# A change to a kernel

A Trainium2 kernel in Tile for eight cores. Each change is traced through the code before it is run; then its result is given, and at the end why.

## The reference

~~~python
import jax, jax.numpy as jnp
from jax import lax
import numpy as np
D_MODEL = 1024
BATCH = 1
SEQ = 2048
DEPTH = 1
GLA_HEADS = 4
GLA_WIDTH = 512
GLA_DV = GLA_WIDTH // GLA_HEADS
GLA_DK = GLA_DV // 2
GLA_KEY = GLA_HEADS * GLA_DK
GATE_RANK = 16
GATE_NORMALIZER = 16.0
GLA_CHUNK = 64
SG_GROUPS = 4
SG_WIDTH = 512
SG_CH = SG_WIDTH // SG_GROUPS
SG_CHUNK = 128
MIX_WIDTH = GLA_WIDTH + SG_WIDTH
D_FF = -(-8 * D_MODEL // (3 * 256)) * 256
NORM_EPS = 1e-5
W_Q = GLA_KEY
W_K = GLA_KEY
W_V = GLA_WIDTH
W_GLR = GATE_RANK
W_GOUT = GLA_WIDTH
W_SU = SG_WIDTH
W_SV = SG_WIDTH
IN_COLS = W_Q + W_K + W_V + W_GLR + W_GOUT + W_SU + W_SV
SPLITS = (W_Q,
          W_Q + W_K,
          W_Q + W_K + W_V,
          W_Q + W_K + W_V + W_GLR,
          W_Q + W_K + W_V + W_GLR + W_GOUT,
          W_Q + W_K + W_V + W_GLR + W_GOUT + W_SU)
kernel_name = "gla_sgu_parallel_hybrid_block"
def rms_norm(x, w):
    xf = x.astype(jnp.float32)
    y = xf * lax.rsqrt(jnp.mean(xf * xf, axis=-1, keepdims=True) + NORM_EPS)
    return (y * w.astype(jnp.float32)).astype(x.dtype)
def layer_norm(x, w, b):
    xf = x.astype(jnp.float32)
    mu = jnp.mean(xf, axis=-1, keepdims=True)
    var = jnp.mean(jnp.square(xf - mu), axis=-1, keepdims=True)
    y = (xf - mu) * lax.rsqrt(var + NORM_EPS)
    return (y * w.astype(jnp.float32) + b.astype(jnp.float32)).astype(x.dtype)
def gla_chunked(q, k, v, log_a):
    B, T, H, DK = q.shape
    DV = v.shape[-1]
    C = GLA_CHUNK
    N = T // C
    def blk(t):
        return t.reshape(B, N, C, H, t.shape[-1])
    q, k, v, log_a = blk(q), blk(k), blk(v), blk(log_a)
    b = jnp.cumsum(log_a, axis=2)
    b_last = b[:, :, -1:]
    q_dec = q * jnp.exp(b)
    k_inv = k * jnp.exp(-b)
    k_end = k * jnp.exp(b_last - b)
    scores = jnp.einsum('bnihd,bnjhd->bnhij', q_dec, k_inv)
    causal = jnp.tril(jnp.ones((C, C), dtype=bool))
    scores = jnp.where(causal, scores, jnp.zeros((), scores.dtype))
    o_intra = jnp.einsum('bnhij,bnjhe->bnihe', scores, v)
    u = jnp.einsum('bnjhd,bnjhe->nbhde', k_end, v)
    decay = jnp.moveaxis(jnp.exp(b_last[:, :, 0]), 1, 0)
    def step(state, inp):
        d, un = inp
        return d[..., None] * state + un, state
    s0 = jnp.zeros((B, H, DK, DV), q.dtype)
    _, s_prev = lax.scan(step, s0, (decay, u))
    o_inter = jnp.einsum('bnihd,nbhde->bnihe', q_dec, s_prev)
    return (o_intra + o_inter).reshape(B, T, H, DV)
def spatial_gate(u, v, ln_w, ln_b, w_s, b_s):
    B, T, G, Cc = v.shape
    N = T // SG_CHUNK
    v = layer_norm(v, ln_w, ln_b).reshape(B, N, SG_CHUNK, G, Cc)
    causal = jnp.tril(jnp.ones((SG_CHUNK, SG_CHUNK), dtype=bool))
    w = jnp.where(causal, w_s, jnp.zeros((), w_s.dtype))
    mixed = jnp.einsum('gts,bnsgc->bntgc', w, v) + jnp.transpose(b_s)[None, None, :, :, None]
    return u * mixed.reshape(B, T, G, Cc)
def setup_float32(seed: int = 0) -> dict:
    key = jax.random.key(0)
    ks = jax.random.split(key, 20)
    f32 = jnp.float32
    def nrm(k, shape, scale):
        return jax.random.normal(k, shape, f32) * scale
    return {
        "x": jax.random.normal(ks[0], (BATCH, SEQ, D_MODEL), f32),
        "norm1_w": 1.0 + nrm(ks[1], (DEPTH, D_MODEL), 0.02),
        "w_in": nrm(ks[2], (DEPTH, D_MODEL, IN_COLS), D_MODEL ** -0.5),
        "w_gate_up": nrm(ks[3], (DEPTH, GATE_RANK, GLA_KEY), GATE_RANK ** -0.5),
        "b_gate_up": nrm(ks[4], (DEPTH, GLA_KEY), 0.1),
        "gla_norm_w": 1.0 + nrm(ks[5], (DEPTH, GLA_DV), 0.02),
        "sg_ln_w": 1.0 + nrm(ks[6], (DEPTH, SG_GROUPS, SG_CH), 0.02),
        "sg_ln_b": nrm(ks[7], (DEPTH, SG_GROUPS, SG_CH), 0.02),
        "sg_w_s": nrm(ks[8], (DEPTH, SG_GROUPS, SG_CHUNK, SG_CHUNK), SG_CHUNK ** -0.5),
        "sg_b_s": 1.0 + nrm(ks[9], (DEPTH, SG_GROUPS, SG_CHUNK), 0.02),
        "w_out": nrm(ks[10], (DEPTH, MIX_WIDTH, D_MODEL), MIX_WIDTH ** -0.5),
        "norm2_w": 1.0 + nrm(ks[11], (DEPTH, D_MODEL), 0.02),
        "w_ffn_gate": nrm(ks[12], (DEPTH, D_MODEL, D_FF), D_MODEL ** -0.5),
        "w_ffn_up": nrm(ks[13], (DEPTH, D_MODEL, D_FF), D_MODEL ** -0.5),
        "w_ffn_down": nrm(ks[14], (DEPTH, D_FF, D_MODEL), D_FF ** -0.5),
        "final_norm_w": 1.0 + nrm(ks[15], (D_MODEL,), 0.02),
    }
def reference_float32(x, norm1_w, w_in, w_gate_up, b_gate_up, gla_norm_w, sg_ln_w, sg_ln_b,
              sg_w_s, sg_b_s, w_out, norm2_w, w_ffn_gate, w_ffn_up, w_ffn_down,
              final_norm_w):
    B, T, _ = x.shape
    f32 = jnp.float32
    h = x
    for l in range(DEPTH):
        n = rms_norm(h, norm1_w[l])
        z = jnp.einsum('btd,dc->btc', n, w_in[l])
        q, k, v, g_lr, g_out, su, sv = jnp.split(z, SPLITS, axis=-1)
        qh = q.reshape(B, T, GLA_HEADS, GLA_DK).astype(f32) * (GLA_DK ** -0.5)
        kh = k.reshape(B, T, GLA_HEADS, GLA_DK).astype(f32)
        vh = v.reshape(B, T, GLA_HEADS, GLA_DV).astype(f32)
        gk = jnp.einsum('btr,rk->btk', g_lr, w_gate_up[l]) + b_gate_up[l]
        log_a = (jax.nn.log_sigmoid(gk.astype(f32)) / GATE_NORMALIZER).reshape(B, T, GLA_HEADS, GLA_DK)
        o = gla_chunked(qh, kh, vh, log_a)
        o = rms_norm(o, gla_norm_w[l]) * jax.nn.silu(g_out.reshape(B, T, GLA_HEADS, GLA_DV).astype(f32))
        o_gla = o.reshape(B, T, GLA_WIDTH).astype(x.dtype)
        su = jax.nn.gelu(su, approximate=False).reshape(B, T, SG_GROUPS, SG_CH)
        sv = jax.nn.gelu(sv, approximate=False).reshape(B, T, SG_GROUPS, SG_CH)
        o_sg = spatial_gate(su, sv, sg_ln_w[l], sg_ln_b[l], sg_w_s[l], sg_b_s[l]).reshape(B, T, SG_WIDTH)
        mix = jnp.concatenate([o_gla, o_sg], axis=-1)
        h = h + jnp.einsum('btc,cd->btd', mix, w_out[l])
        n2 = rms_norm(h, norm2_w[l])
        a = jnp.einsum('btd,df->btf', n2, w_ffn_gate[l])
        bu = jnp.einsum('btd,df->btf', n2, w_ffn_up[l])
        h = h + jnp.einsum('btf,fd->btd', jax.nn.silu(a) * bu, w_ffn_down[l])
    return rms_norm(h, final_norm_w)
_first_inputs = setup_float32
def setup_float32(seed=0):
    import zlib
    import numpy as np
    out = dict(_first_inputs(seed))
    spreads = {}
    factors = {'b_gate_up': 3.391,
     'gla_norm_w': 6.367,
     'sg_ln_w': 8.0,
     'sg_ln_b': 8.0,
     'sg_b_s': 7.039,
     'norm2_w': 4.461,
     'final_norm_w': 2.863}
    for name, (base, spread) in spreads.items():
        noise = np.random.default_rng([zlib.crc32(name.encode()), seed]).standard_normal(out[name].shape)
        drawn = base * np.exp(spread * noise) if base else spread * noise
        out[name] = __import__('jax').numpy.asarray(drawn.astype(out[name].dtype))
    for name, factor in factors.items():
        out[name] = (out[name] * factor).astype(out[name].dtype)
    return out
_narrow_inputs = setup_float32
def setup_float32(seed=0):
    out = dict(_narrow_inputs(seed))
    wider = {'gla_norm_w': 3.64, 'sg_ln_w': 4.49, 'sg_ln_b': 4.52, 'sg_b_s': 3.78, 'final_norm_w': 3.22}
    for name, times in wider.items():
        mean = out[name].mean()
        out[name] = (mean + times * (out[name] - mean)).astype(out[name].dtype)
    return out
_drawn_inputs = setup_float32
def setup_float32(seed=0):
    import zlib
    import numpy as np
    out = dict(_drawn_inputs(seed))
    spreads = {}
    factors = {}
    for name, (base, spread) in spreads.items():
        noise = np.random.default_rng([zlib.crc32(name.encode()), seed]).standard_normal(out[name].shape)
        drawn = base * np.exp(spread * noise) if base else spread * noise
        out[name] = __import__('jax').numpy.asarray(drawn.astype(out[name].dtype))
    for name, factor in factors.items():
        out[name] = (out[name] * factor).astype(out[name].dtype)
    return out
def setup_inputs():
    return {k: jnp.asarray(v).astype(jnp.bfloat16) for k, v in setup_float32(0).items()}
def reference(**inputs):
    out = reference_float32(**{k: v.astype(jnp.float32) for k, v in inputs.items()})
    return jax.tree.map(lambda v: v.astype(jnp.bfloat16), out)
~~~

## The kernel

This version passes the check below. Parts that the changes do not touch are left out, as marked.

~~~python
import numpy as np
import ml_dtypes
import concourse.bass as bass
import concourse.tile as tile
from concourse import libnrt, mybir
BF = mybir.dt.bfloat16
F32 = mybir.dt.float32
ACT = mybir.ActivationFunctionType
ALU = mybir.AluOpType
ENG = mybir.EngineType
GROUPS = [list(range(8))]
P = 128
KD = 8
T = 256
NT = 2
FF = 2816
NF = FF // P
EPS = 1e-5
def input_shard_spec():
    return {"x": (None, ("core_a", "core_b", "hbm"), None)}
def _bf(a):
    return np.ascontiguousarray(a.astype(ml_dtypes.bfloat16))
def kernel(tc, ins, outs):
# ... lines 24 to 31 left out
    V, S, G, PE = nc.vector, nc.scalar, nc.gpsimd, nc.tensor
# ... lines 33 to 37 left out
    with ExitStack() as es:
# ... lines 39 to 45 left out
        def psum(name, tag="mm", bufs=4, dtype=F32, cols=512):
            return ps.tile([P, cols], dtype, name=name, tag=tag, bufs=bufs)
        def route(arm):
            r = arm.logical % 8
            dst = libnrt.logical_to_physical_core_id(arm.logical - r, arm.node_id_4)
            pa = libnrt.PhysicalAddress.from_phys(dst)
            return r, pa, libnrt.get_dma_mask_from_physical(arm.pa.phys, dst)
        def arrivals(arm):
            base = arm.logical - arm.logical % 8
            dst = arm.pa.phys
            return sum(
                bin(libnrt.get_dma_mask_from_physical(libnrt.logical_to_physical_core_id(base + r, arm.node_id_4), dst)).count("1")
                for r in range(1, 8))
        es.enter_context(tc.manual_schedule(engines={ENG.PE, ENG.SP, ENG.DVE, ENG.Activation, ENG.Pool}))
        warm = cp.tile([P, 512], BF, name="warm")
        V.memset(warm[:], 0.0)
        S.preload_act_table_set("natural_log_exp_and_others")
        ident = cp.tile([P, P], BF, name="ident")
        G.memset(ident[:], 0.0)
        G.affine_select(out=ident[:], in_=ident[:], compare_op=ALU.not_equal, fill=1.0, base=0, pattern=[[-1, P]], channel_multiplier=1)
        urecv = gl.tile([P, 8, 256], BF, name="urecv")
        drecv = gl.tile([P, 8, 2], F32, name="drecv")
        xch_cm = tc.collective(replica_groups=GROUPS, shared_outs=[urecv[:], drecv[:]], sems=2)
        xch = xch_cm.__enter__()
        def small(eng, dst, src):
            eng.dma_start(out=dst, in_=src)
        x_sb = gl.tile([P, NT, 1024], BF, name="x_sb")
        vecw = cp.tile([P, 16], BF, name="vecw")
        wf4 = cp.tile([P, 256], BF, name="wf4")
        vecg = cp.tile([P, P], BF, name="vecg")
        wgu = cp.tile([P, 256], BF, name="wgu")
        glt = gl.tile([P, NT, P], BF, name="glt")
        for z in (wgu, vecg, glt):
            V.memset(z[:], 0.0)
        nc.sync.dma_start(out=x_sb[:, 0, :], in_=x[0, 0:P, :])
        nc.sync.dma_start(out=x_sb[:, 1, :], in_=x[0, P:2 * P, :])
        small(nc.scalar, vecw[:, 0:8], ins["norm1_w"][0, :].rearrange("(p k) -> p k", k=KD))
        wqk = wp.tile([P, KD, 512], BF, name="wqk", tag="wA", bufs=5)
# ... lines 84 to 86 left out
        small(nc.gpsimd, vecg[2:3, :], ins["gla_norm_w"][:, :])
        def win_load(t_, lo, n):
            return nc.sync.dma_start(out=t_, in_=w_in[0, :, lo:lo + n].rearrange("(p k) c -> p k c", k=KD))
        def win_half(t_, lo, n, hf):
            return nc.sync.dma_start(out=t_, in_=w_in[0, :, lo:lo + n].rearrange("(p k) c -> p k c", k=KD)[:, hf * 4:hf * 4 + 4, :])
        def wtile(name, n, tag, bufs):
            return wp.tile([P, KD, n], BF, name=name, tag=tag, bufs=bufs)
# ... lines 94 to 103 left out
        smask = cp.tile([P, P], BF, name="smask")
        ws = cp.tile([P, 4, P], BF, name="ws")
        bs_bc = cp.tile([P, 512], BF, name="bs_bc")
        lnb_bc = cp.tile([P, 512], BF, name="lnb_bc")
        lnw_bc = cp.tile([P, 512], BF, name="lnw_bc")
        rmask = cp.tile([P, 8], F32, name="rmask")
        pid = nc.sync.partition_id()
        small(nc.sync, smask[:], smask_d[:, :])
        small(nc.sync, rmask[:], rank_d[bass.ds(pid, 1), :].broadcast_to([P, 8]))
        epsc = cp.tile([P, 1], F32, name="epsc")
        V.memset(epsc[:], EPS)
        win_load(wsu[:, :, 0:256], 1552, 256)
        small(nc.sync, lnw_bc[:], ins["sg_ln_w"][:, :, :].rearrange("o g c -> o (g c)").broadcast_to([P, 512]))
        small(nc.sync, lnb_bc[:], ins["sg_ln_b"][:, :, :].rearrange("o g c -> o (g c)").broadcast_to([P, 512]))
        small(nc.sync, vecw[:, 8:16], ins["norm2_w"][0, :].rearrange("(p k) -> p k", k=KD))
        for a in range(4):
            small(nc.sync, wf4[a * 32:(a + 1) * 32, :], ins["final_norm_w"][a * 256:(a + 1) * 256].rearrange("(o c) -> o c", o=1).broadcast_to([32, 256]))
        small(nc.sync, ws[:], ins["sg_w_s"][0, :, :, :].rearrange("g t s -> t g s"))
        small(nc.sync, bs_bc[:], ins["sg_b_s"][:, :, :].rearrange("o g t -> o (g t)").broadcast_to([P, 512]))
        mhalf = cp.tile([P, 8], F32, name="mhalf")
        V.memset(mhalf[:], -0.5)
        ones_b = cp.tile([P, P], BF, name="ones_b")
        V.memset(ones_b[:], 1.0)
        ones_c = ones_b[:, 0:1]
        qz = gl.tile([P, 2, 2, T], BF, name="qz")
        V.memset(qz[:], 0.0)
        qgz = gl.tile([P, 2, 2, T], BF, name="qgz")
        V.memset(qgz[:], 0.0)
        def mean_eps(tmp, ss, n, scale):
            V.tensor_scalar(tmp[0:ss.shape[0], 0:n], ss, scale, EPS, ALU.mult, ALU.add)
        def rsq(dst, tmp, n):
            G.tensor_tensor(dst, tmp[0:dst.shape[0], 0:n], mhalf[0:dst.shape[0], 0:n], ALU.pow)
        def rstd_of(dst, ss, n, scale):
            tmp = sp.tile([P, 8], F32, name="ms", tag="ms")
            mean_eps(tmp, ss, n, scale)
            rsq(dst, tmp, n)
        def diag(col):
            hi = sp.tile([P, P], BF, name="dgh", tag="dgh")
            lo = sp.tile([P, P], BF, name="dgl", tag="dgl")
            V.tensor_scalar(hi[:], ident[:], col, None, ALU.mult)
            V.scalar_tensor_tensor(lo[:], ident[:], col, hi[:], ALU.mult, ALU.subtract)
            return hi, lo
        def row_mm(r_ps, t, dg):
            for i, part in enumerate(dg):
                PE.matmul(r_ps[:, t * P:(t + 1) * P], ones_b[:], part[:], start=(i == 0 and t == 0), stop=(i == 1), skip_group_check=True)
        def feat(dst_ps, w, src, c0, j):
            for k in range(KD):
                PE.matmul(dst_ps[:, j * T:(j + 1) * T], w[:, k, c0:c0 + P], src[:, k, :], start=(k == 0), stop=(k == KD - 1))
        def tok(dst_ps, w, src, t):
            for k in range(KD):
                PE.matmul(dst_ps[:], src[:, k, t * P:(t + 1) * P], w[:, k, :], start=(k == 0), stop=(k == KD - 1))
        wm_ps = psum("wm_ps")
        for i in range(5):
            PE.matmul(wm_ps[:], warm[:, 0:P], warm[:], start=True, stop=True)
        vT = cp.tile([P, 32], F32, name="vT")
        V.tensor_copy(vT[:, 0:8], vecw[:, 0:8])
        nT = ap.tile([P, KD, T], BF, name="nT", tag="nT", bufs=1)
        xT = gl.tile([P, KD, T], BF, name="xT")
        ss1 = cp.tile([P, NT], F32, name="ss1")
        rs1 = cp.tile([P, NT], F32, name="rs1")
        pts = []
        for t in range(NT):
            if t == 0:
                pt = [ps.tile([P, 4, P], BF, name="xT_ps", tag="tr", bufs=2) for _ in range(2)]
                where = [(k // 4, k % 4) for k in range(KD)]
            else:
                pt = [ps.tile([P, 4, P], BF, name="xT_ps", tag="o", bufs=2) for _ in range(2)]
                pt.append(ps.tile([P, 4, P], BF, name="xT_ps", tag="mm", bufs=4))
                where = [(0, 0), (0, 1), (0, 2), (0, 3), (1, 0), (1, 1), (2, 0), (2, 1)]
            if t == 1:
                PE.matmul(wm_ps[:], warm[:, 0:P], warm[:], start=True, stop=True)
            for k in range(KD):
                PE.transpose(pt[where[k][0]][:, where[k][1], :], x_sb[:, t, k:1024:KD], ident[:])
            pts.append(pt)
            junk = sp.tile([P, 1024], BF, name="junk", tag="junk", bufs=1)
            S.activation(junk[:], x_sb[:, t, :], ACT.Square, accum_out=ss1[:, t:t + 1])
            if t == 1:
                ms1 = sp.tile([P, 8], F32, name="ms", tag="ms")
            for hf in range(2):
                ksl = slice(hf * 4, hf * 4 + 4)
                if t == 1 and hf == 1:
                    for k in range(4, 6):
# ... lines 186 to 191 left out
                V.tensor_tensor(nT[:, ksl, t * P:(t + 1) * P], pt[hf][:],
                                vT[:, hf * 4:hf * 4 + 4].unsqueeze(2).broadcast_to([P, 4, P]), ALU.mult)
        for hf in range(2):
            S.copy(xT[:, hf * 4:hf * 4 + 4, 0:P], pts[0][hf][:])
# ... lines 196 to 199 left out
        rmb = cp.tile([P, 8], F32, name="rmb")
        zero8 = cp.tile([P, 8], F32, name="zero8")
        V.memset(zero8[:], 0.0)
        glr_ps = psum("glr_ps")
        def k_mm(m, ks, c0, n):
            for k in ks:
                PE.matmul(k_ps[:, m * T + c0:m * T + c0 + n], wqk[:, k, 256 + m * P:256 + (m + 1) * P], nT[:, k, c0:c0 + n],
                          start=(m == 0 and k == 0 and c0 == 0), stop=(k == KD - 1), skip_group_check=True)
        for t in range(NT):
            for m in range(2):
                k_mm(m, range(4), t * P, P)
            for k in range(KD):
                PE.matmul(glr_ps[:, t * 16:(t + 1) * 16], nT[:, k, t * P:(t + 1) * P], wglr[:, k, :], start=(k == 0), stop=(k == KD - 1), skip_group_check=True)
        V.tensor_tensor(glt[:, :, 0:16], glr_ps[:, 0:32].rearrange("p (t c) -> p t c", t=NT), rs1[:].unsqueeze(2).broadcast_to([P, NT, 16]), ALU.mult)
        k_mm(0, range(4, KD), 0, T)
        vg_ps = ps.tile([P, 1024], BF, name="vg_ps", tag="tr", bufs=2)
# ... lines 216 to 218 left out
        glr = gl.tile([P, T], BF, name="glr")
# ... lines 220 to 229 left out
        R1 = gl.tile([P, T], F32, name="R1")
        nTs = gl.tile([P, KD, T], BF, name="nTs")
        R1b = R1[:].unsqueeze(1).broadcast_to([P, 2, T])
        za = gl.tile([P, 2, T], F32, name="za")
        zm = gl.tile([P, 2, T], F32, name="zm", tag="zm", bufs=1)
        B = gl.tile([P, 2, T], F32, name="B")
        bt = gl.tile([P, 3, 2], F32, name="bt")
        DD = gl.tile([P, 3, 2], F32, name="DD")
        ekt = gl.tile([P, 2, T], BF, name="ekt")
        ktot = gl.tile([P, 2, T], BF, name="ktot")
        k_sb = gl.tile([P, 2, T], BF, name="k_sb")
        v_sb = gl.tile([P, NT, 512], BF, name="v_sb")
        for m in range(2):
            S.activation(za[:, m, :], gk[m][:, 0:T], ACT.Abs, bias=vT[:, 8 + m:9 + m])
            V.tensor_scalar(zm[:, m, :], gk[m][:, 0:T], vT[:, 8 + m:9 + m], 0.0, ALU.add, ALU.min)
        for m in range(2):
            S.activation(za[:, m, :], za[:, m, :], ACT.Exp, scale=-1.0)
# ... lines 247 to 251 left out
        V.tensor_copy(R1[:], r1_ps[:, 0:T])
        G.tensor_tensor(nTs[:], nT[:], R1[:].unsqueeze(1).broadcast_to([P, KD, T]), ALU.mult)
        for m in range(2):
            V.tensor_tensor_scan(B[:, m, :], zm[:, m, :], za[:, m, :], 0.0, ALU.add, ALU.subtract)
# ... lines 256 to 258 left out
        dsend = gl.tile([P, 2], F32, name="dsend")
        V.tensor_copy(dsend[:], bt[:, 2, :])
        inc2 = xch.remote_dma_broadcast_einops(drecv[:], dsend[:], remote_sem=xch.sems[0], repeat="R p f -> S p R f")
        V.tensor_tensor(bt[:, 1, :], bt[:, 2, :], bt[:, 0, :], ALU.subtract)
        S.activation(DD[:], bt[:], ACT.Exp)
# ... lines 264 to 268 left out
        for k in range(KD):
            if k == 4:
                kT = gl.tile([P, NT, 256], BF, name="kT")
                kt_ps = ps.tile([P, NT, 256], BF, name="kt_ps", tag="tr", bufs=2)
# ... lines 273 to 277 left out
        Bl = gl.tile([P, 2, 4, 64], F32, name="Bl", tag="zm", bufs=1)
        B4 = B[:].rearrange("p m (c j) -> p m c j", j=64)
        V.tensor_copy(Bl[:, :, 0, :], B4[:, :, 0, :])
        for m in range(2):
            V.tensor_tensor(Bl[:, m, 1:4, :], B4[:, m, 1:4, :], B4[:, m, 0:3, 63:64].broadcast_to([P, 3, 64]), ALU.subtract)
        Bl2 = Bl[:].rearrange("p m c j -> p m (c j)")
        en = gl.tile([P, 2, T], BF, name="en")
        S.activation(en[:], Bl2, ACT.Exp, scale=-1.0 / 16)
        V.tensor_copy(kT[:], kt_ps[:])
        q_sb = gl.tile([P, 2, T], BF, name="q_sb")
# ... lines 288 to 291 left out
        def sv_mm(t, ks):
            for k in ks:
                PE.matmul(sv_pss[t][:], nTs[:, k, t * P:(t + 1) * P], wsv[:, k, :], start=(k == 0), stop=(k == KD - 1))
# ... lines 295 to 302 left out
        u0 = gl.tile([P, 256], F32, name="u0")
        S.copy(u0[:], ut[0][:, 0:256])
        ep = gl.tile([P, 2, T], BF, name="ep")
        S.activation(ep[:], Bl2, ACT.Exp, scale=1.0 / 16)
        V.tensor_scalar(rmb[:], rmask[:], 1e4, -1e4, ALU.mult, ALU.add)
        kinv = gl.tile([P, 2, T], BF, name="kinv")
        V.tensor_tensor(kinv[:], k_sb[:], en[:], ALU.mult)
        usend = gl.tile([P, 256], BF, name="usend")
        for m in range(2):
            ucopy = V.scalar_tensor_tensor(usend[:, m * P:(m + 1) * P], u0[:, m * P:(m + 1) * P], DD[:, 1, m:m + 1], ut[1][:, m * P:(m + 1) * P], ALU.mult, ALU.add)
        kend = gl.tile([P, 4, P], BF, name="kend")
        kv4 = kinv[:].rearrange("p m (t c j) -> p (m t) c j", c=2, j=64)
        ep4 = ep[:].rearrange("p m (t c j) -> p (m t) c j", c=2, j=64)
        G.tensor_copy(kend[:, :, 64:P], kv4[:, :, 1, :])
        inc = xch.remote_dma_broadcast_einops(urecv[:], usend[:], remote_sem=xch.sems[1], repeat="R p f -> S p R f")
        xch.wait_inc(xch.sems[0], inc2, acquire=[drecv[:]])
        Lm = gl.tile([P, 2, 8], F32, name="Lm")
        Lc = gl.tile([P, 2, 8], F32, name="Lc")
        W = gl.tile([P, 2, 8], F32, name="W")
        V.tensor_tensor(Lm[:], drecv[:].rearrange("p r m -> p m r"), rmask[:].unsqueeze(1).broadcast_to([P, 2, 8]), ALU.mult)
        V.tensor_tensor(qz[0:64, 0, :, :], q_sb[0:64, :, :], ep[0:64, :, :], ALU.mult)
        for m in range(2):
            V.tensor_tensor_scan(Lc[:, m, :], Lm[:, m, :], zero8[:], 0.0, ALU.add, ALU.subtract)
        V.tensor_tensor(qz[64:128, 1, :, :], q_sb[64:128, :, :], ep[64:128, :, :], ALU.mult)
        V.scalar_tensor_tensor(Lm[:], Lc[:], -1.0, rmb[:].unsqueeze(1).broadcast_to([P, 2, 8]), ALU.mult, ALU.add)
        for m in range(2):
            S.activation(W[:, m, :], Lm[:, m, :], ACT.Exp, bias=Lc[:, m, 7:8])
        V.tensor_tensor(kend[:, :, 0:64], kv4[:, :, 0, :], ep4[:, :, 0, 63:64].broadcast_to([P, 4, 64]), ALU.mult)
        def decayed_q(h):
            hs = slice(h * 64, h * 64 + 64)
            src = qz[hs, h, :, :].rearrange("p m (t c j) -> p (m t) c j", c=2, j=64)
            dst = qgz[hs, h, :, :].rearrange("p m (t c j) -> p (m t) c j", c=2, j=64)
            G.tensor_copy(dst[:, :, 0, :], src[:, :, 0, :])
            G.tensor_tensor(dst[:, :, 1, :], src[:, :, 1, :], ep4[hs, :, 0, 63:64].broadcast_to([64, 4, 64]), ALU.mult)
        for h in range(2):
            decayed_q(h)
        xch.wait_inc(xch.sems[1], inc, acquire=[urecv[:]])
        xch_cm.__exit__(None, None, None)
        held = win_load(wsu[:, :, 256:512], 1808, 256)
        tc.add_manual_dep(held.ins, ucopy.ins.name, mybir.DependencyInfo(mybir.DependencyClass.Sync, mybir.DependencyReason.DATA))
        wgo = wtile("wgo", 512, "wA", 5)
        win_load(wgo[:], 1040, 512)
        wo = wp.tile([P, KD, 1024], BF, name="wo", tag="wo", bufs=1)
        for hf in (1, 0):
            nc.sync.dma_start(out=wo[:, hf * 4:hf * 4 + 4, :], in_=w_out[0, hf * 512:(hf + 1) * 512, :].rearrange("(k p) c -> p k c", p=P))
        fgroups = [(i * 512, 512) for i in range(5)] + [(2560, 256)]
        wgt, wut = [], []
        for gi, (lo, n) in enumerate(fgroups):
            for w, lst, nm in ((w_g, wgt, "wg"), (w_u, wut, "wu")):
                a = wtile(f"{nm}{gi}", 512, "wB", 6)[:, :, 0:n]
                nc.sync.dma_start(out=a, in_=w[0, :, lo:lo + n].rearrange("(p k) c -> p k c", k=KD))
                lst.append(a)
        wdt = []
        for gi, (lo, n) in enumerate(fgroups):
            d = wp.tile([P, 4, 1024], BF, name=f"wd{gi}", tag="wA", bufs=5) if gi < 5 else wp.tile([P, KD, 1024], BF, name="wd5", tag="wo", bufs=1)
            nc.sync.dma_start(out=d[:, 0:n // P, :], in_=w_d[0, lo:lo + n, :].rearrange("(k p) c -> p k c", p=P))
            wdt.append(d)
        uw = gl.tile([P, 7, 256], BF, name="uw")
        sinb = gl.tile([P, NT, 256], BF, name="sinb")
        for m, E in ((1, G), (0, V)):
            E.tensor_tensor(uw[:, :, m * P:(m + 1) * P], urecv[:, 0:7, m * P:(m + 1) * P], W[:, m, 0:7].unsqueeze(2).broadcast_to([P, 7, P]), ALU.mult)
            msl = slice(m * P, (m + 1) * P)
            E.tensor_tensor(uw[:, 0:3, m * P:(m + 1) * P], uw[:, 0:3, m * P:(m + 1) * P], uw[:, 3:6, m * P:(m + 1) * P], ALU.add)
            E.tensor_tensor(uw[:, 0:2, msl], uw[:, 0:2, msl], uw[:, 2:7:4, msl], ALU.add)
            E.tensor_tensor(sinb[:, 0, msl], uw[:, 0, msl], uw[:, 1, msl], ALU.add)
        vh = gl.tile([P, NT, 512], BF, name="vh")
        vn = gl.tile([P, NT, 512], BF, name="vn")
        sT = gl.tile([P, NT, 4, P], BF, name="sT")
        svs = []
        for t in range(NT):
            sv_mm(t, range(2, KD) if t == 0 else range(KD))
            sv = sp.tile([P, 512], BF, name="sv", tag="sv")
            S.activation(sv[:], sv_pss[t][:], ACT.Gelu)
# ... lines 376 to 387 left out
        for t in range(NT):
            st6 = sp.tile([P, 4, 6], F32, name="st6", tag="st6")
            mv = sp.tile([P, 4, 2], F32, name="mv", tag="mv")
# ... lines 391 to 394 left out
            rs = sp.tile([P, 4], F32, name="rs_ln", tag="rs_ln")
# ... lines 396 to 398 left out
        for t in range(NT):
            V.tensor_tensor(sT[:, t, :, :], s_pss[t][:].rearrange("p (h i) -> p h i", h=4),
                            smask[:].unsqueeze(1).broadcast_to([P, 4, P]), ALU.mult)
        su = gl.tile([P, 4, T], BF, name="su")
        su_pss = [psum("su_ps")]
        for i in range(2):
            feat(su_pss[0], wsu, nTs, i * P, i)
        wt_ps = ps.tile([P, 4, P], BF, name="wt_ps", tag="tr", bufs=2)
        for g in range(4):
            PE.transpose(wt_ps[:, g, :], ws[:, g, :], ident[:])
        wsT = cp.tile([P, 4, P], BF, name="wsT")
# ... lines 410 to 413 left out
        for t in range(NT):
            nb = sp.tile([P, 4], F32, name="nb", tag="nb")
            V.scalar_tensor_tensor(nb[:], mvs[t][:, :, 0], -1.0, rss[t][:], ALU.mult, ALU.mult)
            nbs.append(nb)
        for g in range(4):
            V.tensor_scalar(vn[:, 0, g * P:(g + 1) * P], svs[0][:, g * P:(g + 1) * P], rss[0][:, g:g + 1], nbs[0][:, g:g + 1], ALU.mult, ALU.add)
        G.tensor_tensor(za[:, 0, :].rearrange("p (m c) -> p m c", m=2), sinb[:, 0, :].rearrange("p (m c) -> p m c", m=2),
                        DD[:, 0, :].unsqueeze(2).broadcast_to([P, 2, P]), ALU.mult)
        G.tensor_tensor(sinb[:, 1, :], za[:, 0, :], u0[:], ALU.add)
        for j in range(2):
# ... lines 424 to 427 left out
        V.tensor_copy(vT[:, 11:19], vecw[:, 8:16])
        V.tensor_tensor(wsT[:], wt_ps[:], smask[:].unsqueeze(1).broadcast_to([P, 4, P]), ALU.mult)
        for t in range(NT):
            V.tensor_tensor(vn[:, t, :], vn[:, t, :], lnw_bc[:], ALU.mult)
            V.tensor_tensor(vh[:, t, :], vn[:, t, :], lnb_bc[:], ALU.add)
        sgo = gl.tile([P, NT, 512], BF, name="sgo")
        mixT = gl.tile([P, KD, T], BF, name="mixT")
        ops_ = [psum("o_ps", tag="o", bufs=2) for t in range(NT)]
        def o_mm(t):
            o_ps = ops_[t]
            for hd in range(4):
                m, h = hd // 2, hd % 2
                osl = o_ps[:, hd * P:(hd + 1) * P]
                PE.matmul(osl, sT[:, t, hd, :], v_sb[:, t, hd * P:(hd + 1) * P], start=(hd == 0), stop=False, skip_group_check=True)
                PE.matmul(osl, qgz[:, h, m, t * P:(t + 1) * P], sinb[:, t, m * P:(m + 1) * P], start=False, stop=(hd == 3), skip_group_check=True)
        def mix_mm(t):
            mx_ps = psum("mx_ps")
            for g in range(4):
                gsl = slice(g * P, (g + 1) * P)
                PE.matmul(mx_ps[:, gsl], vh[:, t, gsl], wsT[:, g, :], start=True, stop=True, skip_group_check=True)
            mb = sp.tile([P, 512], BF, name="mb", tag="og")
            V.tensor_tensor(mb[:], mx_ps[:], bs_bc[:], ALU.add)
            V.tensor_tensor(mixT[:, 4:8, t * P:(t + 1) * P], mb[:].rearrange("p (g t) -> p g t", g=4), su[:, :, t * P:(t + 1) * P], ALU.mult)
        ogs, dos, sos = [], [], []
        go_ps = [None, None]
        for t in range(NT):
# ... lines 454 to 456 left out
            if t == 0:
                o_mm(0)
                o_mm(1)
                for u in range(NT):
                    so = sp.tile([P, 4], F32, name="so", tag="so")
                    jk = sp.tile([P, P], BF, name="jk", tag="jk")
# ... lines 463 to 468 left out
        for t in range(NT):
            ro = sp.tile([P, 4], F32, name="ro", tag="ro")
            rstd_of(ro[:], sos[t][:], 4, 1.0 / P)
            ros.append(ro)
            if t == 0:
                og = sp.tile([P, 512], BF, name="og", tag="og")
                V.tensor_tensor(og[:], ops_[0][:], sgo[:, 0, :], ALU.mult)
                ogs.append(og)
        for t in range(NT):
            do = sp.tile([P, 4, P], BF, name="do", tag="do")
            V.tensor_tensor(do[:], ident[:].unsqueeze(1).broadcast_to([P, 4, P]), ros[t][:].unsqueeze(2).broadcast_to([P, 4, P]), ALU.mult)
            dos.append(do)
            if t == 0:
                og = sp.tile([P, 512], BF, name="og", tag="og")
                V.tensor_tensor(og[:], ops_[1][:], sgo[:, 1, :], ALU.mult)
                ogs.append(og)
        def normed_o(t):
            ot_ps = ps.tile([P, 4, P], F32, name="ot_ps", tag="tr", bufs=2)
            for hd in range(4):
                PE.matmul(ot_ps[:, hd, :], ogs[t][:, hd * P:(hd + 1) * P], dos[t][:, hd, :], start=True, stop=True, skip_group_check=True)
            V.tensor_scalar(mixT[:, 0:4, t * P:(t + 1) * P], ot_ps[:], vT[:, 10:11], None, ALU.mult)
        hps = []
        for ks in (range(4, 8), range(4)):
            for j in range(4):
                if ks[0] == 4:
                    hps.append(psum("h_ps"))
                    if j >= 2:
                        normed_o(j - 2)
                for i in range(2):
                    d0 = j * 2 + i
                    for k in ks:
                        PE.matmul(hps[j][:, i * T:(i + 1) * T], wo[:, k, d0:1024:KD], mixT[:, k, :], start=(k == 4 and i == 0), stop=(k == 3), skip_group_check=True)
        hT = ap.tile([P, KD, T], F32, name="hT")
        n2T = ap.tile([P, KD, T], BF, name="n2T", tag="nT", bufs=1)
        sq2 = gl.tile([P, KD, T], BF, name="sq2")
        for j in range(4):
            jsl = slice(j * 2, j * 2 + 2)
            V.tensor_tensor(hT[:, jsl, :], hps[j][:].rearrange("p (i t) -> p i t", i=2), xT[:, jsl, :], ALU.add)
            k = j * 2
            V.tensor_scalar(n2T[:, k, :], hT[:, k, :], vT[:, 11 + k:12 + k], None, ALU.mult)
            S.activation(n2T[:, k + 1, :], hT[:, k + 1, :], ACT.Copy, scale=vT[:, 12 + k:13 + k])
            S.activation(sq2[:, jsl, :], hT[:, jsl, :], ACT.Square)
        S.preload_act_table_set("sqrt_and_others")
        acc2 = cp.tile([P, T], BF, name="acc2")
        V.tensor_tensor(sq2[:, 0:2, :], sq2[:, 0:2, :], sq2[:, 2:4, :], ALU.add)
        V.tensor_tensor(sq2[:, 4:6, :], sq2[:, 4:6, :], sq2[:, 6:8, :], ALU.add)
        V.tensor_tensor(sq2[:, 0:2, :], sq2[:, 0:2, :], sq2[:, 4:6, :], ALU.add)
        V.tensor_tensor(acc2[:], sq2[:, 0, :], sq2[:, 1, :], ALU.add)
        def gate_up(dst, w, fp, ks):
            for i in range(2):
                f = fp * 2 + i
                for k in ks:
                    PE.matmul(dst[:, i * T:(i + 1) * T], w[f // 4][:, k, (f % 4) * P:(f % 4) * P + P], n2T[:, k, :],
                              start=(k == 0 and i == 0), stop=(k == KD - 1), skip_group_check=True)
        ab = [(psum("a_ps"), psum("b_ps"))]
        for ks in (range(6), range(6, 8)):
            gate_up(ab[0][0], wgt, 0, ks)
            gate_up(ab[0][1], wut, 0, ks)
        gl_cm.__exit__(None, None, None)
        fp_ = es.enter_context(tc.sbuf_pool(name="ffn", bufs=1, reuse_waits="tile"))
        gT = fp_.tile([P, NF, T], BF, name="gT")
        R2 = fp_.tile([P, T], F32, name="R2")
        R2b = R2[:].unsqueeze(1).broadcast_to([P, 2, T])
        pieces = [(0, 128), (128, 80), (208, 48)]
        ev = [fp_.tile([P, 8, (n + 31) // 32, 256], BF, name=f"every{i}") for i, (_, n) in enumerate(pieces)]
        for e in ev:
            G.memset(e[:], 0.0)
        yhs = [fp_.tile([P, KD, P], BF, name=f"yh{i}") for i in range(2)]
        for i in range(2):
            G.memset(yhs[i][:], 0.0)
        sqa = fp_.tile([P, P], F32, name="sqa")
        wdp = [None] * 6
        def regroup(E, f):
            g, i = f // 4, f % 4
            if wdp[g] is None:
                wdp[g] = wtile(f"wdp{g}", 512, "wB", 6)[:].rearrange("p k c -> p (k c)").rearrange("p (f c) -> p f c", f=4)
            o = wdp[g][:, i, :].rearrange("p (d c) -> p d c", d=KD)
            src = wdt[g][:, i, :].rearrange("p (c d) -> p d c", d=KD)
            if E is S:
                S.copy(o, src)
            else:
                E.tensor_copy(o, src)
        moves = {8: [(G, 0), (S, 1), (S, 2), (V, 3)], 9: [(G, 4), (S, 5), (S, 6), (V, 7)], 10: [(G, 8), (S, 9), (S, 10), (V, 11)]}
        moves_d = [[(G, 14), (S, 12), (V, 13)], [(S, 15)], [(G, 18), (V, 16), (S, 17)], [(S, 19)], [(V, 20)], [(S, 21)], [], []]
        r2_ps = psum("r2_ps", tag="tr", bufs=2)
        for fp in range(NF // 2):
            if fp == 1:
                PE.matmul(r2_ps[:, 0:T], ones_b[:], acc2[:], start=True, stop=True)
                S.activation(R2[:], r2_ps[:, 0:T], ACT.Sqrt, scale=1.0 / 1024, bias=epsc[:])
                S.preload_act_table_set("silu_and_others")
                V.reciprocal(R2[:], R2[:])
            if fp:
                ab.append((psum("a_ps"), psum("b_ps")))
                gate_up(ab[fp][0], wgt, fp, range(KD))
                gate_up(ab[fp][1], wut, fp, range(KD))
            a_ps, b_ps = ab[fp]
            if fp == 0:
                continue
            for q in ((0, 1) if fp == 1 else (fp,)):
                a_ps, b_ps = ab[q]
                ar = fp_.tile([P, 2, T], F32, name="ar", tag="ar", bufs=2)
                V.tensor_tensor(ar[:], a_ps[:].rearrange("p (i t) -> p i t", i=2), R2b, ALU.mult)
                sl = fp_.tile([P, 2, T], BF, name="sl", tag="sl", bufs=2)
                S.activation(sl[:], ar[:], ACT.Silu)
                br = fp_.tile([P, 2, T], F32, name="br", tag="br", bufs=2)
                V.tensor_tensor(br[:], b_ps[:].rearrange("p (i t) -> p i t", i=2), R2b, ALU.mult)
                V.tensor_tensor(gT[:, q * 2:q * 2 + 2, :], br[:], sl[:], ALU.mult)
            for E, f in moves.get(fp, ()):
                regroup(E, f)
        S.preload_act_table_set("sqrt_and_others")
        with tc.collective(replica_groups=GROUPS, shared_outs=[e[:] for e in ev], sems=7) as cc:
            class Piece:
                def __init__(self, pi):
                    self.pi = pi
                    self.lo, self.n = pieces[pi]
                    self.nb = (self.n + 31) // 32
                    self.w = self.nb * 32
                    self.y = [psum("y_ps", tag="o", bufs=2) if i % 2 == 0 else psum("y_ps") for i in range(4)]
                    self.yh = yhs[pi % 2]
                    self.last = pi == len(pieces) - 1
                    self.Z = fp_.tile([P, 4, 256], BF, name="Z", tag="Z", bufs=2)
                    self.acc4 = fp_.tile([P, 4, 4, 32], BF, name="acc4", tag="acc4", bufs=1)
                    self.sq4 = [fp_.tile([P, 4, 4, 32], BF, name="sq4", tag=f"sq4{i}", bufs=1) for i in range(2)]
                def ysl(self, d):
                    return self.y[d % 4][:, (d // 4) * P:(d // 4) * P + self.n]
                def mm(self, d, fs):
                    for f in fs:
                        lhs = wdt[f // 4][:, f % 4, d:1024:KD] if self.pi == 0 else wdp[f // 4][:, f % 4, d * P:(d + 1) * P]
                        PE.matmul(self.ysl(d), lhs, gT[:, f, self.lo:self.lo + self.n],
                                  start=(f == 0 and d < 4), stop=(f == NF - 1), skip_group_check=True)
                def rep4(self, t):
                    return t.rearrange("p (b j) -> p b j", j=32).unsqueeze(2).broadcast_to([P, self.nb, 4, 32])
                def turn(self, d):
                    V.transpose(self.Z[:, 0:self.nb, d:256:KD], self.yh[:, d, 0:self.w].rearrange("p (b j) -> p b j", j=32))
                def evac(self, d):
                    n, w = self.n, self.w
                    V.tensor_tensor(self.yh[:, d, 0:n], self.ysl(d), hT[:, d, self.lo:self.lo + n], ALU.add)
                    y4 = self.rep4(self.yh[:, d, 0:w])
                    if d == KD - 1:
                        V.tensor_tensor(self.sq4[1][:, 0:self.nb], y4, y4, ALU.mult)
                    elif d == KD - 2:
                        V.tensor_tensor(self.acc4[:, 0:self.nb], self.rep4(sqa[:, 0:w]), self.rep4(self.sq[:, 0:w]), ALU.add)
                        S.activation(self.sq4[0][:, 0:self.nb], y4, ACT.Square)
                    elif d == 0:
                        S.activation(sqa[:, 0:w], self.yh[:, d, 0:w], ACT.Square)
                    else:
                        if d > 1:
                            V.tensor_tensor(sqa[:, 0:w], sqa[:, 0:w], self.sq[:, 0:w], ALU.add)
                        self.sq = fp_.tile([P, P], F32, name="sq", tag="sq", bufs=2)
                        S.activation(self.sq[:, 0:w], self.yh[:, d, 0:w], ACT.Square)
                    self.turn(d)
                    if d == KD - 1:
                        V.tensor_tensor(self.Z[:, 0:self.nb], self.Z[:, 0:self.nb], wf4[:].unsqueeze(1).broadcast_to([P, self.nb, 256]), ALU.mult)
                def finish(self):
                    n, pi, lo, nb = self.n, self.pi, self.lo, self.nb
                    ss = psum("ss_ps", tag="tr", bufs=2)
                    for b in range(nb):
                        for i, part in enumerate((self.acc4, *self.sq4)):
                            PE.matmul(ss[:, b:b + 1], part[:, b].rearrange("p a j -> p (a j)"), ones_c, start=(i == 0 and b == 0), stop=(i == 2), skip_group_check=True)
                    rsf = fp_.tile([P, 4], F32, name="rsf", tag="rsf", bufs=2)
                    fin = ev[pi][:, 0]
                    S.activation(rsf[:, 0:nb], ss[:, 0:nb], ACT.Sqrt, scale=1.0 / 1024, bias=epsc[:])
                    V.reciprocal(rsf[:, 0:nb], rsf[:, 0:nb])
                    for b in range(nb):
                        if b != 1:
                            V.tensor_scalar(fin[:, b, :], self.Z[:, b, :], rsf[:, b:b + 1], None, ALU.mult)
                        else:
                            S.activation(fin[:, b, :], self.Z[:, b, :], ACT.Copy, scale=rsf[:, b:b + 1])
                    e = ev[pi]
                    if self.last:
                        land = [[(slice(0, 64), 0, 1)], [(slice(64, P), 0, 1)], [(slice(a * 32, a * 32 + 16), 1, 2) for a in range(4)]]
                    elif n % 32:
                        land = [[(slice(0, P), 0, nb - 1)], [(slice(a * 32, a * 32 + 16), nb - 1, nb) for a in range(4)]]
                    else:
                        land = [[(slice(0, P), 0, 2)], [(slice(0, P), 2, nb)]]
                    for arm in tc.SwitchCoreId([ENG.Pool], n=128):
                        r, pa, mask = route(arm)
                        if r == 0:
                            cc.wait_entry_barrier(synchronizes=[e[:]])
                            for i, parts in enumerate(land):
                                cc.wait_inc(cc.sems[2 * pi + i], len(parts) * arrivals(arm), acquire=[e[p, 1:8, b0:b1, :] for p, b0, b1 in parts])
                        else:
                            for i, parts in enumerate(land):
                                for p, b0, b1 in parts:
                                    cc.remote_dma(e[p, r, b0:b1, :], fin[p, b0:b1, :], remote_sem=cc.sems[2 * pi + i],
                                                  pid=pa.pnc, routing_id=pa.rid, dma_engine_mask=mask)
                    orow = out[0].rearrange("(r t) (a c) -> t a r c", r=8, a=4)
                    for b in range(nb):
                        t0 = lo + 32 * b
                        m = min(32, lo + n - t0)
                        for a in range(4):
                            nc.sync.dma_start(out=orow[t0:t0 + m, a, :, :], in_=e[a * 32:a * 32 + m, :, b, :])
            prev = None
            for pi in range(len(pieces)):
                pc = Piece(pi)
                if pi == 0:
                    for d in range(2):
                        pc.mm(d, range(NF - 2))
                for d in range(KD):
                    pc.mm(d, range(NF - 2, NF) if pi == 0 and d < 2 else range(NF))
                    if prev is not None and d == pi - 1:
                        prev.finish()
                    pc.evac(d)
                    if pi == 0:
                        for E, f in moves_d[d]:
                            regroup(E, f)
                prev = pc
            prev.finish()
~~~

## The check

Each version is built for the chip and then run in the instruction-level simulator with its race detector on. The run must end, and the outputs must be finite and agree with the reference within bounds. A version can fail by a data race, a semaphore race, a deadlock, NaN or inf, wrong values, a read of memory that it has not written, or a refusal by the build. The simulator fills memory that was never written with NaN and refuses most reads of bytes that still belong to an earlier tile. Tile gives a tile its slot at its first write; tiles of one tag take their slots in the order in which the code first writes them, while other ready work may be reordered; a deadlock over slots is found when the kernel is built. The race detector takes semaphore waits and drains, with what follows from them, as order. Queue order serves between TensorE's matmuls and transposes, except in the row-tile case below; on another engine it does not order a compute instruction's write after an earlier compute instruction's read, whatever the distance. It also counts as data races, when nothing orders them, two engines on one PSUM bank and 32-partition quadrant, reads included; two matmuls from different row tiles of one tiling mode into one bank and quadrant; and two Pool instructions in which different Q7 cores both read or both write the same 16 partitions, the cores being counted from each operand's start partition. A wait on an engine's compute instruction covers its earlier compute instructions. Most reads of SBUF or PSUM bytes last written under another tensor's name are refused, padding included.

## Change 1, to the kernel above

~~~diff
--- before.py
+++ after.py
@@ -530,9 +530,9 @@
         R2 = fp_.tile([P, T], F32, name="R2")
         R2b = R2[:].unsqueeze(1).broadcast_to([P, 2, T])
         pieces = [(0, 128), (128, 80), (208, 48)]
-        ev = [fp_.tile([P, 8, (n + 31) // 32, 256], BF, name=f"every{i}") for i, (_, n) in enumerate(pieces)]
-        for e in ev:
-            G.memset(e[:], 0.0)
+        ev = [nc.dram_tensor(f"gathered{i}", [7, n, 1024], BF) for i, (_, n) in enumerate(pieces)]
+        for e, (_, n) in zip(ev, pieces):
+            nc.sync.dma_start(out=e[:, :, :].flatten().rearrange("(p q c) -> p q c", p=P, c=448), in_=warm[:, 0:448].unsqueeze(1).broadcast_to([P, n // 8, 448]))
         yhs = [fp_.tile([P, KD, P], BF, name=f"yh{i}") for i in range(2)]
         for i in range(2):
             G.memset(yhs[i][:], 0.0)
@@ -576,7 +576,7 @@
             for E, f in moves.get(fp, ()):
                 regroup(E, f)
         S.preload_act_table_set("sqrt_and_others")
-        with tc.collective(replica_groups=GROUPS, shared_outs=[e[:] for e in ev], sems=7) as cc:
+        with tc.collective(replica_groups=GROUPS, shared_outs=[e[:, :, :] for e in ev], sems=7) as cc:
             class Piece:
                 def __init__(self, pi):
                     self.pi = pi
@@ -626,7 +626,7 @@
                         for i, part in enumerate((self.acc4, *self.sq4)):
                             PE.matmul(ss[:, b:b + 1], part[:, b].rearrange("p a j -> p (a j)"), ones_c, start=(i == 0 and b == 0), stop=(i == 2), skip_group_check=True)
                     rsf = fp_.tile([P, 4], F32, name="rsf", tag="rsf", bufs=2)
-                    fin = ev[pi][:, 0]
+                    fin = fp_.tile([P, 4, 256], BF, name="fin", tag="fin", bufs=2)
                     S.activation(rsf[:, 0:nb], ss[:, 0:nb], ACT.Sqrt, scale=1.0 / 1024, bias=epsc[:])
                     V.reciprocal(rsf[:, 0:nb], rsf[:, 0:nb])
                     for b in range(nb):
@@ -636,28 +636,34 @@
                             S.activation(fin[:, b, :], self.Z[:, b, :], ACT.Copy, scale=rsf[:, b:b + 1])
                     e = ev[pi]
                     if self.last:
-                        land = [[(slice(0, 64), 0, 1)], [(slice(64, P), 0, 1)], [(slice(a * 32, a * 32 + 16), 1, 2) for a in range(4)]]
+                        land = [(0, 16, 0, 1), (16, 16, 0, 1), (32, 16, 1, 1)]
                     elif n % 32:
-                        land = [[(slice(0, P), 0, nb - 1)], [(slice(a * 32, a * 32 + 16), nb - 1, nb) for a in range(4)]]
+                        land = [(0, 32, 0, nb - 1), (n - 16, 16, nb - 1, 1)]
                     else:
-                        land = [[(slice(0, P), 0, 2)], [(slice(0, P), 2, nb)]]
+                        land = [(0, 32, 0, 2), (64, 32, 2, nb - 2)]
                     for arm in tc.SwitchCoreId([ENG.Pool], n=128):
                         r, pa, mask = route(arm)
                         if r == 0:
-                            cc.wait_entry_barrier(synchronizes=[e[:]])
-                            for i, parts in enumerate(land):
-                                cc.wait_inc(cc.sems[2 * pi + i], len(parts) * arrivals(arm), acquire=[e[p, 1:8, b0:b1, :] for p, b0, b1 in parts])
+                            cc.wait_entry_barrier(synchronizes=[e[:, :, :]])
+                            for i, (t0, m, _, k) in enumerate(land):
+                                cc.wait_inc(cc.sems[2 * pi + i], 4 * arrivals(arm), acquire=[e[:, t0:t0 + m * k, :]])
                         else:
-                            for i, parts in enumerate(land):
-                                for p, b0, b1 in parts:
-                                    cc.remote_dma(e[p, r, b0:b1, :], fin[p, b0:b1, :], remote_sem=cc.sems[2 * pi + i],
+                            for i, (t0, m, b0, k) in enumerate(land):
+                                j0 = t0 % 32
+                                for a in range(4):
+                                    cc.remote_dma(e[r - 1, t0:t0 + m * k, a * 256:(a + 1) * 256].rearrange("(b j) c -> j b c", j=m),
+                                                  fin[a * 32 + j0:a * 32 + j0 + m, b0:b0 + k, :], remote_sem=cc.sems[2 * pi + i],
                                                   pid=pa.pnc, routing_id=pa.rid, dma_engine_mask=mask)
-                    orow = out[0].rearrange("(r t) (a c) -> t a r c", r=8, a=4)
                     for b in range(nb):
                         t0 = lo + 32 * b
-                        m = min(32, lo + n - t0)
-                        for a in range(4):
-                            nc.sync.dma_start(out=orow[t0:t0 + m, a, :, :], in_=e[a * 32:a * 32 + m, :, b, :])
+                        if t0 + 32 <= lo + n:
+                            nc.sync.dma_start(out=out[0].rearrange("t (a c) -> a t c", a=4)[:, t0:t0 + 32, :], in_=fin[:, b, :])
+                        else:
+                            for a in range(4):
+                                nc.sync.dma_start(out=out[0, t0:t0 + 16, a * 256:(a + 1) * 256], in_=fin[a * 32:a * 32 + 16, b, :])
+                    orow = out[0].rearrange("(r t) c -> r t c", r=8)
+                    for t0, m, _, k in land:
+                        nc.sync.dma_start(out=orow[1:8, lo + t0:lo + t0 + m * k, :], in_=e[:, t0:t0 + m * k, :])
             prev = None
             for pi in range(len(pieces)):
                 pc = Piece(pi)
~~~

### Trace

**Step 1. Inventory.**
- Hunk 1: `ev` changes from three SBUF tiles `[P, 8, nb, 256]` to three DRAM tensors `gathered0..2` of shape `[7, n, 1024]`. The Pool memsets become SP DMAs that copy `warm[:, 0:448]`, broadcast.
- Hunk 2: `shared_outs` names the DRAM views. `sems=7` is unchanged.
- Hunk 3: `fin` becomes its own tile `[P, 4, 256]`, tag `fin`, two buffers. It was slot 0 of `ev`.
- Hunk 4: `land` becomes tuples (t0, m, b0, k). Each entry sends four remote DMAs, one per `a`, into `e[r - 1, ...]`, and the wait is `4 * arrivals(arm)`.
- Hunk 5: stores to `out` split into local rows from `fin` and rows of cores 1..7 from `e`.

**Step 2. The zero fill.** Does the flattened view divide evenly? The tensor has 7·n·1024 = 7168n elements. With p=128 and c=448, q = 7168n/57344 = n/8, which is 16, 10 and 6 for n = 128, 80 and 48. The source is `[P, n // 8, 448]`, the same shape. `warm` is `[P, 512]` BF and `V.memset(warm[:], 0.0)` writes it all, so 448 columns are in range and written under that name. It lives in `cp`, and no printed line frees that pool. A source may repeat in one DMA, and the destination names each element once. This matches in both shape and bytes.

**Step 3. Is the fill reachable on the SP queue?** It is issued after every weight load. The latest loads wait on `wB` slots (gate/up groups 3 to 5 wait for groups 0 to 2), on `wA`, and on `wo`. Those slots are released by matmuls of the mixing part and of early FFN trips, none of which reads `ev`. The first user of `ev` is the collective, after the FFN loop. No cycle forms.

**Step 4. Fill against remote writes.** Could core r land data before core 0 has filled `e`? The DRAM views are passed as `shared_outs`, and the receiver calls `cc.wait_entry_barrier(synchronizes=[e[:, :, :]])`. Senders call nothing explicit, only `cc.remote_dma`, as with `xch`. If the fill's completion is tracked on a raw DRAM tensor as a tile's write is, the barrier covers it. The printed lines do not show how the builder tracks such a tensor. This remains a risk, not a finding.

**Step 5. Remote addressing, piece 0.** `land` is (0,32,0,2), (64,32,2,2). Entry 0: the destination rows 0..63 are viewed "(b j) c -> j b c" with j=32, so `[32, 2, 256]`. The source is `fin[a*32:a*32+32, 0:2, :]`, `[32, 2, 256]`. Row 32b+j takes partition a*32+j, block b. Since `Z` holds 32-token blocks with the four column groups `a` on the partition groups, this is right. Entry 1: j0 = 64 % 32 = 0, rows 64..127 from blocks 2 and 3. For r=7, `e[6]` is the last index, in bounds.

**Step 6. Pieces 1 and 2.** Piece 1: nb=3, n=80, entries (0,32,0,2) and (64,16,2,1). The second takes rows 64..79 from partitions a*32..a*32+15 of block 2. Piece 2: n=48, entries (0,16,0,1), (16,16,0,1), (32,16,1,1). The middle one has j0=16, so partitions a*32+16..a*32+31 go to rows 16..31. The third has j0=0, block 1, rows 32..47. Every row of `[7, n, 1024]` is covered exactly once per sender over the four `a`.

**Step 7. Semaphore values.** Indices are 2·pi+i: 0,1 then 2,3 then 4,5,6, so seven. Each semaphore gets four DMAs from each of seven senders, each with the same `mask`. `arrivals` sums the bit counts of those masks over r=1..7, so the total is 4·arrivals. The earlier four-part case had the same multiplication with 16-partition sends, so the count depends on the mask and not on the 128-partition shape. Each semaphore serves one entry only, so no other entry's increment meets its wait.

**Step 8. `fin` contents and slots.** For each b, either `V.tensor_scalar` or, at b=1, `S.activation` writes `fin[:, b, :]` on all 128 partitions. Remote sends and stores read only b below nb, so no unwritten bytes are read.

Piece 2 reuses piece 0's slot. Its first write must follow the SP stores and the Pool remote sends of piece 0. Are the sends' source reads covered? Tile releases a tile after all its accessors. Whether a remote DMA's local read completion is among them is not visible in these lines. Earlier, `usend` and `dsend` were sources in `gl`, which is closed and succeeded by `ffn` with `reuse_waits="tile"`; that shows source tracking is at least needed there, though it does not settle this call. It is a possible race, and nothing printed removes the tracking.

**Step 9. Local stores.** Piece 0: t0 = 0, 32, 64, 96, all full blocks. Piece 1: t0 = 128, 160 full; 192+32 = 224 > 208, partial, rows 192..207. Piece 2: t0 = 208, 240 ≤ 256 full; 240+32 = 272 > 256, partial, rows 240..255. Every row 0..255 is written once.

The full store has `out` as `[4, 32, 256]` and `in_` as `[128, 256]`. Element order agrees: (a, j, c) against partition a*32+j, c. SBUF keeps its partitions in dim 0, as the Trainium skill's DMA page requires, and that page derives the engine count from each side's own slowest dimension: 4 and 128 give k=4. The two sides need not be split alike on the chip. Whether the builder demands equal shapes is not shown; the other DMAs in view have equal ones.

**Step 10. Gathered stores.** `orow[1:8, lo + t0:lo + t0 + m * k, :]` is `[7, m*k, 1024]`, the shape of `e[:, t0:t0+m*k, :]`. Rows are r·256 + lo + t0, with `e` index r−1, correct. On core 0 the read follows the `acquire` of the same rows. On the other cores `e` holds the fill, so the read sees zeros and not NaN. The DMA page says only a full completion semaphore orders a dependent DMA, and the acquire plus fill dependency must supply it.

**Step 11. Remaining legality.** SBUF falls by 36,864 bytes per partition for `ev` and rises by 4,096 for `fin`. `fin` is BF and in SBUF, fine for VectorE and ScalarE. The hang page treats a remote DMA into HBM as an existing case. `V.transpose` is the VectorE form, so no crossbar transpose accompanies these writes. Two Pool memset groups are gone, and the collective's readiness now rests on the SP fill.

**Step 12. Weighing.** Addresses, counts, shapes and coverage all hold. Open risks, in order of being met: a builder objection to DRAM shared outputs or to the `[4, 32, 256]` against `[128, 256]` store, then the fill against remote writes of step 4, then an untracked source read at `fin` reuse. None is established. The riskiest new access is the SP read of `e` after remote writes, closed by `cc.wait_inc(..., 4 * arrivals(arm), acquire=[e[:, t0:t0 + m * k, :]])`. The forecast is a pass, with moderate confidence.

Verdict before the run: it passes the check (chance of passing: 60 in 100).

### Result

The version passed the check.

## Why change 1 passed

A near version produced NaN or inf:

~~~text
concourse.bass_interp.WorkerFailure: Worker process crashed during simulation: 2 (exit code 1), 5 (exit code 1), 7 (exit code 1), 8 (exit code 1)
Worker 2 raised bass_rust.NonfiniteError: gathered0 has 458752 nan elements, 100%
(The other workers' errors are in this exception's `raised`, and on stderr.)
~~~

From that version to this one:

~~~diff
--- before.py
+++ after.py
@@ -532,4 +532,6 @@
         pieces = [(0, 128), (128, 80), (208, 48)]
         ev = [nc.dram_tensor(f"gathered{i}", [7, n, 1024], BF) for i, (_, n) in enumerate(pieces)]
+        for e, (_, n) in zip(ev, pieces):
+            nc.sync.dma_start(out=e[:, :, :].flatten().rearrange("(p q c) -> p q c", p=P, c=448), in_=warm[:, 0:448].unsqueeze(1).broadcast_to([P, n // 8, 448]))
         yhs = [fp_.tile([P, KD, P], BF, name=f"yh{i}") for i in range(2)]
         for i in range(2):
~~~

The easiest place to break is the store that every core runs: `nc.sync.dma_start(out=orow[1:8, lo + t0:lo + t0 + m * k, :], in_=e[:, t0:t0 + m * k, :])`. It stands outside `tc.SwitchCoreId`, but only the core with r == 0 receives. On the other seven, no remote DMA ever writes `e`. Their only writer is the new SP fill of `gathered0` to `gathered2` from `warm`, which `V.memset(warm[:], 0.0)` made zero.

The near version lacks exactly that fill. Its message, `gathered0 has 458752 nan elements, 100%`, is 7·64·1024: likely the first `land` entry's read, rows 0 to 63, on a core that receives nothing. The rule is the checker's: never-written memory holds NaN. The kernel before the change had `G.memset(e[:], 0.0)` for the same purpose.

On the receiver, `cc.wait_inc(..., 4 * arrivals(arm), acquire=[e[:, t0:t0 + m * k, :]])` holds its later reads of those rows until the count arrives, though the call itself executes nothing. The stores stand after the join of the arms, which makes up the count on the cores whose arm announced none, so those cores do not wait for arrivals that never come. Four sends per sender per entry match the factor 4. The tuples cover rows 0 to n−1 once, and the seven semaphores serve one entry each. `cc.wait_entry_barrier(synchronizes=[e[:, :, :]])` names the buffer that the fill writes; the run reports no race between fill and arrivals. A run on a chip: not run.

The trace in hindsight. The forecast was right. Steps 2 and 10 decided it: the fill covers all of `[7, n, 1024]`, and on the cores that receive nothing the read "sees zeros and not NaN". Step 12 then named only the `wait_inc` for the riskiest read, which serves the receiving core alone.

Step 1 names a fifth hunk, but the diff has four; the stores to `out` are in the fourth. One sentence of step 11 is false: "Two Pool memset groups are gone". One loop is gone, three memsets for the three `ev` buffers; the `yhs` memsets stay.

The pass settles, for the simulator, the doubts of step 4 (fill before arrivals), step 8 (reuse of the `fin` slots) and step 9 (`[4, 32, 256]` stored from `[128, 256]` builds). Steps 4, 8 and 9 left builder behaviour open as unseen.

To carry over. When a gathered buffer moves to memory that only one core receives into, while every core still stores from it, check which line writes those bytes on the cores that receive nothing.
